# A change to a kernel

A Trainium2 kernel in raw Bass. Each change is traced through the code before it is run; then its result is given, and at the end why.

## The inputs

From the reference program:

~~~python
D_MODEL = 1024
BATCH = 1
SEQ = 256
DEPTH = 2
DEC_BATCH = 1
DEC_SEQ = 256
PAST_LEN = 128
N_EVEN = (DEPTH + 1) // 2
N_ODD = DEPTH // 2
ALPHA = (2.0 * DEPTH) ** 0.25
BETA = (8.0 * DEPTH) ** -0.25
LN_EPS = 1e-5
D_FF = 2816
CONV_W = 4
CONV_PAD_LEFT = 2
ML_WIDTH = D_MODEL
ML_HEADS = 4
ML_DH = ML_WIDTH // ML_HEADS
ML_QKV_BLOCK = 4
ML_NBLK = ML_WIDTH // ML_QKV_BLOCK
ML_CHUNK = 128
LRU_WIDTH = D_MODEL
LRU_BLOCKS = 16
LRU_BDIM = LRU_WIDTH // LRU_BLOCKS
LRU_C = 8.0
HG_HEADS = 8
HG_DH = 128
HG_WIDTH = HG_HEADS * HG_DH
HG_CHUNK = 16
RET_HEADS = 4
RET_DK = 256
RET_DV = 256
RET_QK_WIDTH = RET_HEADS * RET_DK
RET_WIDTH = RET_HEADS * RET_DV
RET_CHUNK = 128
ROPE_BASE = 10000.0
EVEN_SIZES = [ML_WIDTH, ML_WIDTH, LRU_WIDTH, LRU_WIDTH]
ODD_SIZES = [HG_WIDTH] * 5 + [RET_QK_WIDTH, RET_QK_WIDTH, RET_WIDTH, RET_WIDTH]
EVEN_IN = sum(EVEN_SIZES)
ODD_IN = sum(ODD_SIZES)
kernel_name = 'hybrid_bidir_mlstm_rglru_hgrn2_retnet_encoder'
~~~

The reference program's inputs, by name, type and shape:

~~~text
x_prompt: float32 [1, 256, 1024]
x_sample: float32 [1, 256, 1024]
ffn_a_w_in: float32 [2, 1024, 5632]
ffn_a_w_out: float32 [2, 2816, 1024]
ffn_b_w_in: float32 [2, 1024, 5632]
ffn_b_w_out: float32 [2, 2816, 1024]
ln_g: float32 [2, 3, 1024]
ln_b: float32 [2, 3, 1024]
ev_w_in: float32 [1, 1024, 4096]
ev_w_out: float32 [1, 2048, 1024]
ml_conv_w: float32 [1, 4, 1024]
ml_conv_b: float32 [1, 1024]
ml_wq: float32 [1, 256, 4, 4]
ml_wk: float32 [1, 256, 4, 4]
ml_wv: float32 [1, 256, 4, 4]
ml_w_ig: float32 [1, 2, 3072, 4]
ml_b_ig: float32 [1, 2, 4]
ml_w_fg: float32 [1, 2, 3072, 4]
ml_b_fg: float32 [1, 2, 4]
ml_norm_g: float32 [1, 1024]
lru_conv_w: float32 [1, 4, 1024]
lru_conv_b: float32 [1, 1024]
lru_w_a: float32 [1, 2, 16, 64, 64]
lru_b_a: float32 [1, 2, 1024]
lru_w_x: float32 [1, 2, 16, 64, 64]
lru_b_x: float32 [1, 2, 1024]
lru_lambda: float32 [1, 2, 1024]
od_w_in: float32 [1, 1024, 9216]
od_w_out: float32 [1, 2048, 1024]
hg_lb_logits: float32 [2, 1024]
hg_norm_g: float32 [1, 1024]
ret_norm_g: float32 [1, 1024]
~~~

## The kernel

This version passes the check below. Parts that the changes do not touch are left out, as marked.

~~~python
from contextlib import ExitStack
import concourse.bass as bass
import numpy as np
from concourse import mybir
F32 = mybir.dt.float32
F32R = mybir.dt.float32r
U8 = mybir.dt.uint8
ALU = mybir.AluOpType
ACT = mybir.ActivationFunctionType
P = 128
SEQS, L = 2, 256
T = SEQS * L
SB = L // P
NB = SEQS * SB
D = 1024
KD = D // P
FF = 2816
FT = FF // P
KH = FT // 2
DEPTH = 2
# ... lines 21 to 27 stand in the diff
EV_SLOTS, OD_SLOTS = 5 * KD, 10 * KD
NH = 4
HT = 2
HG = 8
LEVELS = 7
# ... lines 33 to 53 left out
def build(nc, a):
    off = [(nc.sbuf_base + 63) // 64 * 64]
    def at(name, shape, dt, where):
        return nc.alloc_sbuf_tensor_at(name, shape, dt, offset=where)
# ... lines 58 to 62 left out
    def sb(name, shape, dt=F32, area=off):
        t = at("sb_" + name, shape, dt, area[0])
# ... lines 65 to 85 left out
    raw = sb("raw", [P, 2, D])
    wh = sb("wh", [P, 2, D], F32R)
    wl = sb("wl", [P, 2, D], F32R)
# ... lines 89 to 103 left out
    h_at = fa[0]
    h = sb("h", [P, 2, KH, T], F32R, fa)
    tsum = [at(f"sb_tsum{n}", [P, KQ4, L], F32, h_at + ((n // 2) * KH + KH - 4 + 2 * (n % 2)) * T * 4) for n in range(4)]
    lt_at = free + 2 * FT * T * 4
# ... lines 108 to 113 left out
    lt = at("sb_lt", [P, 4, T], F32, lt_at)
# ... lines 115 to 118 left out
    wgp = sb("wgp", [P, KD, 4 * NH, 4], F32, ca)
    wgr = sb("wgr", [P, 2, KD, 4 * NH], F32, ca)
    wkr = sb("wkr", [P, KD, 4, 4], F32, ca)
    assert ca[0] <= h_at
    A_AT = ((0, 1, 2, 3), (8, 9, 10, 11))
# ... lines 124 to 129 stand in the diff
    def groups(i):
        p = i % 2
        return (src[:, A_AT[p][A11]:A_AT[p][A11] + 1, :], two(S2, S3), two(A_AT[p][A12], S1), two(A_AT[p][A22], S4))
# ... lines 133 to 139 stand in the diff
    yB = ma[0]
    yhB = sb("yhB", [P, KD, T], F32R, ma)
    ylB = sb("ylB", [P, KD, T], F32R, ma)
    q_all = at("sb_q_all", [P, KD, T], F32, free)
    k_all = at("sb_k_all", [P, KD, T], F32, free + KD * T * 4)
    tmp = ma[0]
    va = [tmp]
    vT = sb("vT", [P, NB, D], F32, va)
    e0 = [ev_area[0] - 4 * T * 4]
    thT = at("sb_thT", [P, SB, ROWS], F32, e0[0] + 2048)
    den = at("sb_den", [P, SB, 4], F32, e0[0] + 3072)
    rden = at("sb_rden", [P, SB, 4], F32, e0[0] + 3072 + 64)
# ... lines 152 to 182 left out
    gst = at("sb_gst", [P, KD, T], F32, yB + KD * T * 4)
    vst = at("sb_vst", [P, KD, NB, P], F32, yB)
# ... lines 185 to 225 left out
    with ExitStack() as ctx:
# ... lines 227 to 232 left out
        hi_done, lo_done, w_used = sem("hi_done"), sem("lo_done"), sem("w_used")
# ... lines 234 to 245 left out
        silu_done, glu_done, h_done = sem("silu_done"), sem("glu_done"), sem("h_done")
        a_in, a22_in = [sem("a_in0"), sem("a_in1")], [sem("a22_in0"), sem("a22_in1")]
        s13_done, s2_done, s4_done = sem("s13_done"), sem("s2_done"), sem("s4_done")
# ... lines 249 to 252 left out
        t_sum, t_hi, t_lo = sem("t_sum"), sem("t_hi"), sem("t_lo")
# ... lines 254 to 288 left out
        stages_ffn = [n0 for kind, n0, _ in stages if kind == "ffn"]
# ... lines 290 to 320 left out
        class Slot:
            def __init__(self, n0, i, per, j, home=None):
                self.half, self.par = n0 // 2 + (per // 2) * i + j // 2, j % 2
                self.n = 2 * self.half + self.par
                self.raw, self.wh, self.wl = home[self.par] if home else (t[:, self.par, :] for t in (raw, wh, wl))
# ... lines 326 to 333 stand in the diff
        def loads(fi, i):
            return 16 * ((NS + 1 - i % 2) // 2 * fi + i // 2 + 1)
        def last_of(c, p):
            i = CHUNKS[c][1] - 1
            return i if i % 2 == p else i - 1
# ... lines 339 to 345 left out
        def _(sync):
# ... lines 347 to 349 left out
                sync.dma_start(sl.raw[:, 0:kt * P], w).then_inc(raw_in[sl.par], 16)
            def stream(w, first, n, kt, n0, begun=0):
                with sync.Fori(begun // 2, n // 2) as i:
                    for j in range(2):
                        load(slot_of(w, first + 2 * i + j), kt, Slot(n0, i, 2, j))
# ... lines 355 to 362 stand in the diff
                    after = None
                if after:
                    sync.wait_ge(hi_done, after.n + 3)
                    sync.wait_ge(lo_done, after.n + 3)
                else:
                    sync.wait_ge(lo_s[2], G - 1)
                at_ = A_AT[p][0]
                sync.dma_start(src_c[:, at_ * T:(at_ + 3) * T], w[:, 0:3 * T]).then_inc(a_in[p], 16)
                if not after:
                    sync.wait_ge(lo_s[3], G - 1)
                sync.dma_start(src_c[:, (at_ + 3) * T:(at_ + 4) * T], w[:, 3 * T:4 * T]).then_inc(a22_in[p], 16)
            def ffn(fi, n0, begun):
                def fs(f):
                    return ffn_slot(n0, f)
                def plain(f):
# ... lines 378 to 387 stand in the diff
                        sync.dma_start(t[:], a[name]).then_inc(const_in, 16)
                    sync.dma_start(con[:], a["con"][:, 0:NC - P]).then_inc(const_in, 16)
                for c, (i0, i1) in enumerate(CHUNKS):
                    for i in range(i0, i1):
                        pair_in(fi, i)
                    for j in range(2):
                        sync.wait_ge(lo_s[2], NS * fi + last_of(c, j) + 1)
                        out((OUT0, OUT1)[c] + j)
                    if c == 0:
                        for f in range(OUT0 + 2, OUT1):
# ... lines 398 to 411 left out
            sync.dma_start(raw[:, 0, 0:D // 2], first[:, 0:D // 2]).then_inc(first_in, 16)
            sync.dma_start(raw[:, 0, D // 2:D], first[:, D // 2:D]).then_inc(raw_in[0], 16)
# ... lines 414 to 419 left out
            for j in range(2, 4):
                load(slot_of(a["w_in"], j), KD, ffn_slot(0, j))
            for kind, n0, fi in stages:
                if kind == "ffn":
                    ffn(fi, n0, 4 if n0 == 0 else 0)
                elif kind == "even":
                    def slot(j):
                        load(slot_of(a["w_ev"], j), KD, Slot(n0, 0, 2, j))
                    for t in range(KD):
# ... lines 429 to 435 left out
                        if t == 0:
                            sync.wait_ge(w_used, n0 + 2)
# ... lines 438 to 449 left out
                else:
                    for j in range(4):
                        load(slot_of(a["w_od"], j), KD, Slot(n0, 0, 2, j))
                    sync.wait_ge(w_used, n0 + 2)
                    sync.dma_start(odc[:], a["odc"]).then_inc(late_in, 16)
                    stream(a["w_od"], 0, OD_SLOTS, KD, n0, begun=4)
                    stream(a["w_odo"], 0, KD, KD, n0 + OD_SLOTS)
            for q in range(SEQS):
                m = SEQS * (len(stages) - 1) + q
                for k in range(KD):
                    if q == 1:
                        sync.wait_ge(x_act, len(BY_ACT) * m + k + 1)
                    elif k in BY_ACT:
# ... lines 463 to 468 left out
        def _(pool):
            pool.sem_inc(lo_done, 2)
            def lo(kt, sl):
                pool.wait_ge(hi_done, sl.n + 3)
                n = kt * P
                pool.tensor_tensor(sl.wl[:, 0:n], sl.raw[:, 0:n], sl.wh[:, 0:n].bitcast(F32),
                                   ALU.subtract).then_inc(lo_done, 1)
            def los(n, kt, n0, last, begun=False, ln=None, where=None):
                if begun:
                    lo(kt, Slot(n0, 0, 2, 2))
                with pool.Fori(int(begun), n // 2 - 1) as i:
                    for j in range(1, 3):
                        lo(kt, Slot(n0, i, 2, j, where))
                lo(kt, Slot(n0, n // 2 - 1, 2, 1, where))
                if last:
                    if ln is not None:
                        pool.wait_ge(sq_done, KD * ln + KD - 2)
                    if where:
                        pool.wait_ge(lo_done, Slot(n0, n // 2 - 1, 2, 1).n + 3)
                    lo(last, Slot(n0, n // 2 - 1, 2, 2))
            def low_of_x(n, q, tiles):
                g = SEQS * n + q
                for k in tiles:
# ... lines 492 to 494 left out
                    pool.tensor_tensor(xl[:, k, part(q)], x[:, k, part(q)], xh[:, k, part(q)].bitcast(F32),
                                       ALU.subtract).then_inc(xl_pool, 1)
            def centre(ln, q=0):
# ... lines 498 to 500 left out
                for k in SUB_POOL:
                    pool.tensor_tensor(x[:, k, part(q)], x[:, k, part(q)], mean,
                                       ALU.subtract).then_inc(sub_pool, 1)
            for q in range(SEQS):
                low_of_x(0, q, LOW_POOL)
            for st, (kind, n0, fi) in enumerate(stages):
                more = st < len(stages) - 1
                if kind == "ffn":
                    pool.wait_ge(lo_done, n0 + OUT0 + 2)
                    for f in range(OUT0, OUT1 + 1):
                        lo(KH, ffn_slot(n0, f))
                    los(KD, KH, n0 + OUT1, KD if more else 0, ln=st, where=OUT_HOME)
                elif kind == "even":
                    for j in range(2, 5):
                        lo(KD, Slot(n0, 0, 2, j))
# ... lines 516 to 526 left out
                    lo(KD, Slot(n0, 0, 2, EV_POOL))
                    with pool.Fori((EV_POOL + 1) // 2, EV_SLOTS // 2 - 1) as i:
                        for j in range(2):
                            lo(KD, Slot(n0, i, 2, j))
                    for j in range(EV_SLOTS - 2, EV_SLOTS + 1):
                        lo(KD, Slot(n0, 0, 2, j))
                    los(KD, KD, n0 + EV_SLOTS, KD if more else 0, ln=st)
                else:
                    los(OD_SLOTS, KD, n0, KD, begun=True)
# ... lines 536 to 545 left out
        def _(pe):
            pe.sem_inc(w_used, 2)
            def proj_late(bank, kt, sl, rh, rl, between=()):
# ... lines 549 to 559 left out
                mm.then_inc(w_used, 1)
            def proj(bank, kt, sl, rh, rl, start=True, stop=True, ks=None):
# ... lines 562 to 571 left out
                if end == kt:
                    mm.then_inc(w_used, 1)
# ... lines 574 to 577 left out
            def of_x(bank, sl, ks=None):
                proj(bank, KD, sl, x_h, x_l, ks=ks)
            def of_x_late(bank, sl):
                proj_late(bank, KD, sl, x_h, x_l)
            def pair(banks, sls, n, rest=None):
# ... lines 583 to 636 left out
                first_low(KD - 1).then_inc(w_used, 1)
# ... lines 638 to 641 left out
                mm.then_inc(w_used, 1)
            def first_pair():
# ... lines 644 to 701 left out
                mm.then_inc(w_used, 1)
# ... lines 703 to 706 left out
                mm.then_inc(w_used, 1)
            def product(p, i, fi, bank, start, first=False):
                G, b, t_ = NS * fi + i, BLOCK[p], {5: T1, 7: T3, 6: T2, 4: T4}.get(p)
                pe.wait_ge(hi_s[GROUP[p]], G + 1)
                pe.wait_ge(lo_s[GROUP[p]], G + 1)
                if first and t_ is not None:
                    pe.wait_ge(t_lo, 4 * fi + t_ + 1)
                out = ps[:, bank, 0:L]
# ... lines 715 to 722 left out
                    pe.matmul(out, w_l, x_h_, start=False, stop=False, skip_group_check=True)
                    mm = pe.matmul(out, w_h, x_l_, start=False, stop=k == KQ4 - 1,
                                   skip_group_check=True)
                if p in p_mm:
                    mm.then_inc(p_mm[p], 1)
# ... lines 728 to 736 stand in the diff
                    product(1, i, fi, 4 + 2 * (i % 2), True)
                def p4(i):
                    pe.wait_ge(seed2, NS * fi + i + 1)
                    product(4, i, fi, 4 + 2 * (i % 2), False, i == 0)
                def p3(i):
                    pe.wait_ge(c22, NS * fi + i + 1)
                    product(3, i, fi, 2 * (i % 2) + 1, False)
                def p6(i):
# ... lines 745 to 751 stand in the diff
                    product(7, i, fi, 5 + 2 * (i % 2), True, i == 0)
                def p2(i):
                    pe.wait_ge(seed1, NS * fi + i + 1)
                    product(2, i, fi, 2 * (i % 2), False)
                def p5(i):
                    pe.wait_ge(seed2, NS * fi + i + 1)
                    product(5, i, fi, 2 * (i % 2) + 1, False, i == 0)
                for i in range(i0, i1):
                    p1(i)
                    if i > i0:
                        p4(i - 1)
                        p3(i - 1)
                        p6(i)
                        p7(i)
                    else:
                        p7(i)
                        p6(i)
                    p2(i)
                    p5(i)
                p4(i1 - 1)
                p3(i1 - 1)
# ... lines 773 to 776 left out
            def ffn_in(fi, n0, st, rest):
                def fs(f):
                    return ffn_slot(n0, f)
                pe.wait_ge(glu_done, FT * fi + 2)
                if st == 0:
# ... lines 782 to 788 stand in the diff
                    if m == 0:
                        pe.wait_ge(c21, NS * fi + last_of(0, 0) + 1)
                    elif m == 1:
                        pe.wait_ge(e_out, NS * fi + last_of(0, 0) + 1)
                    else:
                        pe.wait_ge(half_out, KD * fi + m - 1)
                    if m == 0:
                        pe.wait_ge(h_done, FT * fi + KH - 1)
                        proj(4, KH, fs(OUT0), h_h, h_l, ks=(0, KH - 1))
                        pe.wait_ge(h_done, FT * fi + KH)
                        proj(4, KH, fs(OUT0), h_h, h_l, ks=(KH - 1, KH))
                    else:
                        proj(4 + m % 2, KH, fs(OUT0 + m), h_h, h_l)
                seven(fi, *CHUNKS[1])
                pe.wait_ge(c21, NS * fi + last_of(1, 0) + 1)
                pe.wait_ge(e_out, NS * fi + last_of(1, 0) + 1)
            def out_phase(ln, n0, kt, rh, rl, late, where=None):
                def tiles(i, first=False):
                    for b in range(2):
                        pe.wait_ge(y_done, YN * ln + (2 if first else 2 * i + b + 1))
                        proj(4 + b, kt, Slot(n0, i, 2, b, where), rh(first and b == 0), rl,
                             ks=(0, kt - late) if first else None)
                    if first:
                        for b in range(2):
                            proj(4 + b, kt, Slot(n0, i, 2, b, where), rh(b == 0), rl, ks=(kt - late, kt))
# ... lines 814 to 817 left out
                for b in range(2):
                    pe.wait_ge(y_done, YN * ln + b + 3)
                    proj_late(4 + b, kt, Slot(n0, 1, 2, b, where), rh(False), rl, {2: centre} if b == 0 else {})
# ... lines 821 to 824 left out
                proj(4, kt, Slot(n0, last, 2, 0, where), rh(False), rl)
                def half(q, first, end):
                    sl = Slot(n0, last, 2, 1, where)
# ... lines 828 to 835 left out
                def sums(q, bank, src, start):
                    return pe.matmul(ps[:, bank[q], part(q)], cn("mean_d"), src[:, part(q)], start=start, stop=not start)
# ... lines 838 to 845 left out
                sl = Slot(n0, last, 2, 1, where)
# ... lines 847 to 858 left out
                half(1, 4, kt).then_inc(w_used, 1)
# ... lines 860 to 862 left out
            def head_var(c, bank, src):
                pe.wait_ge(rsq_done, c + 1)
                pe.wait_ge(hv_done, c + 1)
                pe.matmul(ps[:, bank, :], cn("mean_256"), src, start=True, stop=True).then_inc(hvar_mm, 1)
# ... lines 867 to 1029 left out
            def odd(n0, st, rest):
# ... lines 1031 to 1144 left out
                def scores(r, bank):
                    for q in range(SEQS):
                        for sb_ in range(SB):
                            for z in range(HT):
                                o = q * L + sb_ * P
                                mm = pe.matmul(ps[:, bank + q, sb_ * L:(sb_ + 1) * L], rk[:, r % 2, z, o:o + P],
                                               rq[:, r % 2, z, q * L:(q + 1) * L], start=z == 0, stop=z == HT - 1)
                    mm.then_inc(rqk_mm, 1)
                def values(r, bank):
                    pe.wait_ge(ratt_done, r + 1)
                    for z in range(HT):
                        for q in range(SEQS):
                            for sb_ in range(SB):
                                mm = pe.matmul(ps[:, bank + z, q * L:(q + 1) * L], vst[:, HT * r + z, q * SB + sb_, :],
# ... lines 1159 to 1205 left out
            for st, (kind, n0, fi) in enumerate(stages):
                if kind == "ffn":
# ... lines 1208 to 1211 left out
                    def ffn_y(fresh):
                        def tile(k):
                            if fresh and k in (0, KH - 1):
                                pe.wait_ge(h_done, FT * (fi + 1) - (k == 0))
                            return h_h(k)
                        return tile
                    rest = out_phase(st, n0 + OUT1, KH, ffn_y, h_l, 1, OUT_HOME)
# ... lines 1219 to 1236 left out
        def _(act):
            def split(kt, sl, free_at=None):
                act.wait_ge(raw_in[sl.par], 16 * (sl.half + 1))
                act.wait_ge(w_used, sl.n + 1 if free_at is None else free_at)
                act.activation(sl.wh[:, 0:kt * P], sl.raw[:, 0:kt * P], ACT.Copy).then_inc(hi_done, 1)
            def ln_and_exp():
                act.preload_act_table_set("natural_log_exp_and_others")
            def used(sl):
                act.wait_ge(w_used, sl.n + 3)
# ... lines 1246 to 1257 left out
            def ffn(fi, n0, nxt, ln):
                def fs(f):
                    return ffn_slot(n0, f)
                def silu_plain(j, bank):
                    used(fs(2 * j))
                    act.wait_ge(glu_done, FT * fi + j + 1)
                    act.activation(sg[:, j % 2, :], ps[:, bank, :], ACT.Silu).then_inc(silu_done, 1)
# ... lines 1265 to 1271 stand in the diff
                        if g in (0, 2):
                            act.wait_ge(a_in[p], count)
                        if g == 1:
                            act.wait_ge(s2_done, G + 1)
                        elif g == 2:
                            act.wait_ge(s13_done, G + 1)
                        elif g == 3:
                            act.wait_ge(a22_in[p], count)
                            act.wait_ge(s4_done, G + 1)
                        if i == i0:
                            used(fs(last_slot - 1 + g // 2))
                        elif g == 0:
                            act.wait_ge(p_mm[1], G)
                        elif g == 1:
                            act.wait_ge(p_mm[6], G)
                            act.wait_ge(p_mm[7], G)
                        elif g == 2:
                            act.wait_ge(p_mm[5], G)
                        else:
                            act.wait_ge(p_mm[3], G)
                        lo_, hi_at = GROUP_AT[g]
                        act.activation(hi[:, lo_:hi_at, :], groups(i)[g], ACT.Copy).then_inc(hi_s[g], 1)
                    def copy1(i):
                        act.wait_ge(p_mm[1], NS * fi + i + 1)
                        if i in (0, 1):
                            act.wait_ge(glu_done, FT * fi + i + 3)
# ... lines 1298 to 1303 left out
                    def copy_e(i):
                        G, p = NS * fi + i, i % 2
                        act.wait_ge(p_mm[7], G + 1)
                        if G >= 2:
                            act.wait_ge(c21, G - 1)
                            act.wait_ge(c22, G - 1)
                        act.activation(e_s[:, p, :], ps[:, 5 + 2 * p, 0:L], ACT.Copy).then_inc(e_out, 1)
                    def silu(i):
                        j, p = tile_of(i), i % 2
                        act.wait_ge(p_mm[3], NS * fi + i + 1)
                        act.wait_ge(glu_done, FT * fi + j + 1)
                        act.activation(sg[:, j % 2, :].rearrange("p (s t) -> p s t", s=SEQS),
                                       ps[:, 2 * p:2 * p + 2, 0:L], ACT.Silu).then_inc(silu_done, 1)
                    def high(i):
                        j = tile_of(i)
                        act.wait_ge(glu_done, FT * fi + j + 3)
                        act.activation(h[:, 0, j % KH, :], hf[:, j % 2, :], ACT.Copy).then_inc(hh_done, 1)
                    split_hi(0, i0)
                    split_hi(1, i0)
                    if plain:
# ... lines 1324 to 1330 stand in the diff
                            silu(i - 1)
                        split_hi(3, i)
                        copy2(i)
                        if i > i0:
                            high(i - 1)
                        copy_e(i)
                        if i < i1 - 1:
                            split_hi(1, i + 1)
                    act.wait_ge(p_mm[7], NS * fi + i1)
                    split(KH, fs(outs_))
                    silu(i1 - 1)
                    high(i1 - 1)
                    act.wait_ge(p_mm[3], NS * fi + i1)
# ... lines 1344 to 1358 stand in the diff
                if ln == 0:
                    constants()
                out_splits(n0 + OUT1, KH, nxt, ln, 2, OUT_HOME)
            def out_splits(n0, kt, nxt, ln, begun=1, where=None):
                def squares(k):
# ... lines 1364 to 1367 left out
                for j in range(begun, 5):
                    split(kt, Slot(n0, 0, 2, j, where))
# ... lines 1370 to 1373 left out
                with act.Fori(2, KD // 2 - 1) as i:
                    for j in range(1, 3):
                        split(kt, Slot(n0, i, 2, j, where))
                        squares(2 * i + j - 2)
                split(kt, Slot(n0, KD // 2 - 1, 2, 1, where))
                squares(KD - 3)
                if nxt:
                    split(KD, Slot(n0, KD // 2 - 1, 2, 2))
                squares(KD - 2)
            def layer_norm(ln):
# ... lines 1384 to 1402 left out
                def tile(q, k):
# ... lines 1404 to 1411 left out
                    elif more:
# ... lines 1413 to 1426 left out
                if more:
                    split(KD, Slot(stages[ln + 1][1], 0, 2, 1))
# ... lines 1429 to 1448 left out
            def even(n0):
# ... lines 1450 to 1491 left out
                def gates(t, which=(0, 1)):
                    for g in which:
# ... lines 1494 to 1523 left out
                early = (1, 2)
# ... lines 1525 to 1714 left out
            act.activation(wh[:, 0, 0:D // 2], raw[:, 0, 0:D // 2], ACT.Copy).then_inc(first_hi, 1)
            act.wait_ge(raw_in[0], 16)
            act.activation(wh[:, 0, D // 2:D], raw[:, 0, D // 2:D], ACT.Copy).then_inc(hi_done, 1)
            for q in range(SEQS):
                for k in range(KD):
                    act.wait_ge(x_in[q][k // 2], 16)
                    act.activation(xh[:, k, part(q)], x[:, k, part(q)], ACT.Copy).then_inc(xh_done, 1)
                    if q == 1 and k == 1:
                        split(KD, Slot(0, 0, 2, 1))
            for st, (kind, n0, fi) in enumerate(stages):
# ... lines 1725 to 1727 left out
                elif kind == "even":
# ... lines 1729 to 1735 left out
        def _(dve):
            steps = [0]
            def step(ins, n=None):
                steps[0] += 1
                ins.then_inc(step_done, 1)
                dve.wait_ge(step_done, steps[0] + loop[0])
            loop = [0]
            class passes:
                def __init__(self, var, n, per):
                    self.var, self.n, self.per = var, n, per
                def __enter__(self):
                    loop[0], self.at = self.per * self.var, steps[0]
                def __exit__(self, *_):
                    assert steps[0] - self.at == self.per, (steps[0] - self.at, self.per)
                    steps[0] += self.per * (self.n - 1)
                    loop[0] = 0
            def constants():
# ... lines 1753 to 1756 left out
                dve.tensor_tensor(lb[:, 0, :], l0, lb[:, 2, :], ALU.subtract)
                dve.tensor_tensor(lb[:, 1, :], l1, lb[:, 2, :], ALU.subtract).then_inc(prep_d, 1)
# ... lines 1759 to 1778 left out
            def ffn(fi, n0, st):
                def fs(f):
                    return ffn_slot(n0, f)
                def lo(f):
                    sl = fs(f)
                    dve.wait_ge(lo_done, sl.n + 2)
                    dve.wait_ge(hi_done, sl.n + 3)
                    dve.tensor_tensor(sl.wl[:, 0:D], sl.raw[:, 0:D], sl.wh[:, 0:D].bitcast(F32),
                                      ALU.subtract).then_inc(lo_done, 1)
                def t_low(n):
                    dve.wait_ge(t_hi, 4 * fi + n + 1)
                    dve.tensor_tensor(tt[:, 1, n, :, :], tsum[n][:], tt[:, 0, n, :, :].bitcast(F32),
                                      ALU.subtract).then_inc(t_lo, 1)
                def plain(j, bank):
                    dve.wait_ge(silu_done, FT * fi + j + 1)
                    dve.wait_ge(w_used, fs(2 * j + 1).n + 3)
                    if j >= 2:
                        dve.wait_ge(h_done, FT * fi + j - 1)
                    dve.scalar_tensor_tensor(hf[:, j % 2, :], sg[:, j % 2, :], 0.5, ps[:, bank, :], ALU.mult,
                                             ALU.mult).then_inc(glu_done, 1)
                    dve.wait_ge(glu_done, FT * fi + j + 3)
                    h_j = h[:, 0, j % KH, :]
                    step(dve.tensor_copy(h_j, hf[:, j % 2, :]))
                    dve.tensor_tensor(h[:, 1, j % KH, :], hf[:, j % 2, :], h_j.bitcast(F32),
                                      ALU.subtract).then_inc(h_done, 1)
                def s13(i):
                    p, G = i % 2, NS * fi + i
                    if G:
                        dve.wait_ge(lo_s[2], G)
                        dve.wait_ge(lo_s[1], G)
                    count = loads(fi, i)
                    dve.wait_ge(a_in[p], count)
                    dve.wait_ge(a22_in[p], count)
                    A = A_AT[p][0]
                    dve.tensor_tensor(src[:, S3:S1 + 1, :], src[:, A + A21:A + A21 + 1, :].to_broadcast([P, 2, T]),
                                      src[:, A + A11:A + A22 + 1:A22 - A11, :], ALU.add).then_inc(s13_done, 1)
                def s2(i):
                    dve.wait_ge(s13_done, NS * fi + i + 1)
                    if NS * fi + i:
                        dve.wait_ge(s4_done, NS * fi + i)
                    dve.tensor_tensor(src[:, S2, :], src[:, S1, :], src[:, A_AT[i % 2][A11], :],
                                      ALU.add).then_inc(s2_done, 1)
                def s4(i):
                    dve.wait_ge(s2_done, NS * fi + i + 1)
                    if NS * fi + i:
                        dve.wait_ge(lo_s[3], NS * fi + i)
                    dve.tensor_tensor(src[:, S4, :], src[:, S2, :], src[:, A_AT[i % 2][A12], :],
                                      ALU.add).then_inc(s4_done, 1)
                def split_low(g, i):
                    dve.wait_ge(hi_s[g], NS * fi + i + 1)
                    a_, b_ = GROUP_AT[g]
                    dve.tensor_tensor(low[:, a_:b_, :], groups(i)[g], hi[:, a_:b_, :].bitcast(F32),
                                      ALU.subtract).then_inc(lo_s[g], 1)
                def up_second(i):
                    G, p = NS * fi + i, i % 2
                    dve.wait_ge(p_mm[5], G + 1)
                    dve.wait_ge(e_out, G + 1)
                    dve.wait_ge(glu_done, FT * fi + tile_of(i) + 1)
                    dve.tensor_tensor(up[:, p, L:T], ps[:, 2 * p + 1, 0:L], e_s[:, p, :], ALU.add).then_inc(c22, 1)
                def up_first(i):
                    G, p = NS * fi + i, i % 2
                    dve.wait_ge(p_mm[4], G + 1)
                    dve.tensor_tensor(up[:, p, 0:L], ps[:, 4 + 2 * p, 0:L], e_s[:, p, :], ALU.add).then_inc(c21, 1)
                def glu(i):
                    G, p, j = NS * fi + i, i % 2, tile_of(i)
                    dve.wait_ge(silu_done, FT * fi + j + 1)
                    dve.wait_ge(c21, G + 1)
                    dve.wait_ge(c22, G + 1)
                    dve.wait_ge(h_done, FT * fi + j - 1)
                    dve.scalar_tensor_tensor(hf[:, j % 2, :], sg[:, j % 2, :], -0.5, up[:, p, :], ALU.mult,
                                             ALU.mult).then_inc(glu_done, 1)
                def h_low(i):
                    j = tile_of(i)
                    dve.wait_ge(hh_done, NS * fi + i + 1)
                    dve.tensor_tensor(h[:, 1, j % KH, :], hf[:, j % 2, :], h[:, 0, j % KH, :].bitcast(F32),
                                      ALU.subtract).then_inc(h_done, 1)
                def half_add(m):
# ... lines 1856 to 1873 stand in the diff
                            up_first(i - 1)
                        if i < i1 - 1:
                            s13(i + 1)
                            s2(i + 1)
                        if i > i0:
                            glu(i - 1)
                        split_low(3, i)
                        if i > i0:
                            h_low(i - 1)
                        if i < i1 - 1:
                            split_low(1, i + 1)
                    up_second(i1 - 1)
                    up_first(i1 - 1)
                    glu(i1 - 1)
                    h_low(i1 - 1)
                if st == 0:
                    dve.wait_ge(xh_done, SEQS * KD)
                else:
                    dve.wait_ge(x_act, len(BY_ACT) * SEQS * st)
# ... lines 1893 to 1917 stand in the diff
                s2(CHUNKS[1][0])
                half_add(KD - 2)
                seven(*CHUNKS[1])
            def residual(ln, n0):
# ... lines 1922 to 1925 left out
                for k in range(2):
                    dve.wait_ge(w_used, done(0, k))
# ... lines 1928 to 1930 left out
                dve.tensor_tensor(x[:, 0, :], x[:, 0, :], c, ALU.subtract)
                step(dve.tensor_tensor(x[:, 1, :], x[:, 1, :], c, ALU.subtract))
# ... lines 1933 to 1936 left out
                def from_c(x_k):
                    return dve.tensor_tensor(x_k, x_k, c, ALU.subtract)
                def add(x_k, b, used):
                    dve.wait_ge(w_used, used)
# ... lines 1941 to 1962 left out
            def layer_norm(ln, slots):
                more = ln < len(stages) - 1
                own_, zero = KD - len(SUB_POOL), ps[:, VAR_BANK[0], part(1)]
                def last(q):
# ... lines 1967 to 1969 left out
                    else:
                        dve.wait_ge(w_used, slots + 2)
                    dve.tensor_tensor(x7, x7, ps[:, 5 - q, part(q)], ALU.add).then_inc(y_done, 1)
                def variance(q):
# ... lines 1974 to 1978 left out
                    dve.scalar_tensor_tensor(lt[:, 3, part(q)], ps[:, VAR_BANK[q], part(q)], EPS, lt[:, 0, part(q)],
                                             ALU.add, ALU.subtract).then_inc(var_in, 1)
                def sub(q, k):
# ... lines 1982 to 1984 left out
                    elif k == 0 and more:
                        dve.wait_ge(msq_done, SEQS * ln + 2)
                    elif k == 0:
                        dve.wait_ge(mean_ev, ln + 2)
                    dve.tensor_tensor(x_k, x_k, ps[:, MEAN_BANK[q], part(q)], ALU.subtract).then_inc(sub_done, 1)
# ... lines 1990 to 2029 left out
            def low_of_x(n, q, k):
# ... lines 2031 to 2034 left out
                dve.tensor_tensor(xl[:, k, part(q)], x[:, k, part(q)], xh[:, k, part(q)].bitcast(F32),
                                  ALU.subtract).then_inc(xl_dve, 1)
            def head_eps(c, bank, r):
                dve.wait_ge(hvar_mm, c + 1)
                dve.tensor_scalar(r, ps[:, bank, :], EPS, None, ALU.add).then_inc(hvar_in, 1)
            def head_norm(c, v, r, g, tile, z_, yh, yl):
                dve.wait_ge(hrstd_done, 2 * c + 2)
                step(dve.tensor_tensor(v, v, r[:, None, :].to_broadcast([P, HT, T]), ALU.mult))
                for z in range(HT):
                    ins = dve.scalar_tensor_tensor(v[:, z, :], v[:, z, :], vc(g, tile + z), z_[:, z, :], ALU.mult,
                                                   ALU.mult)
                step(ins)
                y_h = yh[:, bass.ds(tile, HT), :]
                step(dve.tensor_copy(y_h, v))
                dve.tensor_tensor(yl[:, bass.ds(tile, HT), :], v, y_h.bitcast(F32),
                                  ALU.subtract).then_inc(mix_done, 1)
# ... lines 2051 to 2053 left out
            def conv(src, dst, w, b, t):
                for j in range(4):
                    wj = vc(w, KD * j + t)
                    if j:
                        ins = dve.scalar_tensor_tensor(dst[:], src[:, :, j:j + L], wj, dst[:], ALU.mult, ALU.add)
                    elif b:
                        ins = dve.tensor_scalar(dst[:], src[:, :, 0:L], wj, vc(b, t), ALU.mult, ALU.add)
                    else:
                        ins = dve.tensor_scalar(dst[:], src[:, :, 0:L], wj, None, ALU.mult)
                    if j < 3:
                        step(ins)
                return ins
            def even(n0):
# ... lines 2067 to 2075 left out
                def scans(t):
                    for q in range(SEQS):
                        c = slice(q * L, (q + 1) * L)
                        dve.tensor_tensor_scan(ix[:, 0, c], la[:, 0, c], root[:, 0, c], 0.0, ALU.mult, ALU.add)
                        ins = dve.tensor_tensor_scan(ix[:, 1, c][:, ::-1], la[:, 1, c][:, ::-1],
                                                     root[:, 1, c][:, ::-1], 0.0, ALU.mult, ALU.add)
                    ins.then_inc(scan_done, 1)
                    dve.wait_ge(scan_done, t + 1)
                def recurrent_out(t):
# ... lines 2085 to 2091 left out
                    dve.tensor_tensor(ylB[:, t, :], out[:], yhB[:, t, :].bitcast(F32),
                                      ALU.subtract).then_inc(mix_done, 1)
# ... lines 2094 to 2104 left out
                def lo(j):
                    sl = Slot(n0, 0, 2, j)
                    if j == 5:
                        dve.wait_ge(lo_done, sl.n + 2)
                    dve.wait_ge(hi_done, sl.n + 3)
                    dve.tensor_tensor(sl.wl[:, 0:D], sl.raw[:, 0:D], sl.wh[:, 0:D].bitcast(F32), ALU.subtract).then_inc(lo_done, 1)
# ... lines 2111 to 2148 left out
                def scan(dst, d0, d1, op0, op1):
                    for d in range(2):
# ... lines 2151 to 2153 left out
                        ins = dve.tensor_tensor_scan(way(dst[r, :]), d0(r, way), way(d1[r, :]), 0.0, op0, op1)
# ... lines 2155 to 2157 left out
                dve.scalar_tensor_tensor(gi[:], ps[0:ROWS, 4, 0:L], gb[0:ROWS, 0:1], g2[:], ALU.add,
                                         ALU.subtract).then_inc(g_done, 1)
# ... lines 2160 to 2172 left out
                def early_out(f):
                    n = ev_at(f"f{f}")
                    dve.wait_ge(w_used, Slot(n0, 0, 2, n).n + 3)
# ... lines 2176 to 2184 left out
                for h in range(NH):
                    for d, E in enumerate((Ef, Eb)):
                        dve.wait_ge(mb_mm, 4 * h + 3 + d)
                        for q in range(SEQS):
# ... lines 2189 to 2195 left out
                            ins = dve.scalar_tensor_tensor(E[:, q, L:L + P], ps[:, 2 + d, o:o + P], part,
                                                           tri[:, m:m + P], ALU.add, ALU.min)
                        ins.then_inc(t_done, 1)
# ... lines 2199 to 2201 left out
                    for d, E in enumerate((Ef, Eb)):
# ... lines 2203 to 2207 left out
                        ins = dve.tensor_reduce(den[:, d, 2 * d:2 * d + 2], E[:, :, L:L + P], mybir.AxisListType.X,
# ... lines 2209 to 2215 left out
                    for q in range(SEQS):
                        dve.tensor_scalar(att[:, q, 0, :], Eb[:, q, 0:L], r(1, 0, q), None, ALU.mult)
                        ins = dve.tensor_scalar(att[:, q, 1, :], Ef[:, q, 0:L], r(0, 1, q), None, ALU.mult)
                    step(ins)
                    for q in range(SEQS):
                        dve.scalar_tensor_tensor(att[:, q, 0, 0:P], Ef[:, q, L:L + P], r(0, 0, q), att[:, q, 0, 0:P],
                                                 ALU.mult, ALU.add)
                        ins = dve.scalar_tensor_tensor(att[:, q, 1, P:L], Eb[:, q, L:L + P], r(1, 1, q),
                                                       att[:, q, 1, P:L], ALU.mult, ALU.add)
                    ins.then_inc(att_done, 1)
# ... lines 2226 to 2239 left out
            def odd(n0):
# ... lines 2241 to 2260 left out
                def out_of(h):
# ... lines 2262 to 2265 left out
                    dve.tensor_tensor(ylA[:, h, :], ho[:], yhA[:, h, :].bitcast(F32),
                                      ALU.subtract).then_inc(mix_done, 1)
# ... lines 2268 to 2272 left out
                def value_centre(r):
                    for z in range(HT):
                        v = vst[:, HT * r + z, :, :]
                        ins = dve.tensor_tensor(v, v, vmean[:, :, None].to_broadcast([P, NB, P]), ALU.subtract)
# ... lines 2277 to 2317 left out
                def rope(r, bank, dst, done, j):
                    dve.wait_ge(w_used, Slot(n0, 0, 2, j).n + 3)
                    t1, t2 = seqs(ps[:, bank, :]), seqs(ps[:, bank + 1, :])
                    co, si = (v[:, None, :].to_broadcast([P, SEQS, L]) for v in (cos, sin))
                    for k, (t_, v) in enumerate(((t1, co), (t2, si), (t1, si), (t2, co))):
                        ins = dve.tensor_tensor(seqs(rt[:, k, :]), t_, v, ALU.mult)
# ... lines 2324 to 2327 left out
                def early_out(r, z):
                    dve.wait_ge(w_used, Slot(n0, 0, 2, od_ret(r, 4 + z) if r < NH - 1 else od_ret(r, z)).n + 3)
# ... lines 2330 to 2338 left out
                def ret(r):
                    c, more = NH + r, r < NH - 1
                    dve.wait_ge(rqk_mm, r + 1)
                    for st in range(SB):
                        o = 2 * L + 3 * P * r + P * (1 - st)
                        at = 4 if r == 0 else 6
                        ins = dve.tensor_tensor(ratt[:, :, st, :], ps[:, at:at + 2, st * L:(st + 1) * L],
                                                odc[:, None, o:o + L].to_broadcast([P, SEQS, L]), ALU.mult)
                    ins.then_inc(ratt_done, 1)
# ... lines 2348 to 2367 left out
            def first_lows():
                def lo(par, c0, c1, done):
                    c = slice(c0, c1)
                    dve.tensor_tensor(wl[:, par, c], raw[:, par, c], wh[:, par, c].bitcast(F32),
                                      ALU.subtract).then_inc(done, 1)
# ... lines 2373 to 2383 left out
            dve.sem_inc(glu_done, 2)
# ... lines 2385 to 2437 left out
def _layout(v):
# ... lines 2439 to 2472 left out
    f, at = odo[0::2], 5 + 7 * HG - 1
# ... lines 2474 to 2515 left out
~~~

## The check

Each version is built for the chip and then run in the instruction-level simulator with its race detector on. The run must end, and the outputs must be finite and agree with the reference within bounds. A version can fail by a data race, a semaphore race, a deadlock, NaN or inf, wrong values, a read of memory that it has not written, or a refusal by the build. The simulator fills memory that was never written with NaN and refuses most reads of bytes that still belong to an earlier tile. The race detector takes semaphore waits and drains, with what follows from them, as order. Queue order serves between TensorE's matmuls and transposes, except in the row-tile case below; on another engine it does not order a compute instruction's write after an earlier compute instruction's read, whatever the distance. It also counts as data races, when nothing orders them, two engines on one PSUM bank and 32-partition quadrant, reads included; two matmuls from different row tiles of one tiling mode into one bank and quadrant; and two Pool instructions in which different Q7 cores both read or both write the same 16 partitions, the cores being counted from each operand's start partition. A wait on an engine's compute instruction covers its earlier compute instructions. Most reads of SBUF or PSUM bytes last written under another tensor's name are refused, padding included.

## Change 1, to the kernel above

~~~diff
--- before.py
+++ after.py
@@ -21,7 +21,7 @@
 ALPHA = (2.0 * DEPTH) ** 0.25
 EPS = 1e-5
 KQ4 = KD // 2
-PLAIN = 3
+PLAIN = 2
 CHUNKS = ((0, KH - PLAIN), (KH - PLAIN, FT - PLAIN))
 NS = FT - PLAIN
 OUT0, OUT1 = 2 * PLAIN, 2 * PLAIN + KD
@@ -124,6 +124,7 @@
     A11, A21, A12, A22 = range(4)
     S2, S3, S1, S4 = range(4, 8)
     src_c, hi_c, low_c = (t[:].rearrange("p b c -> p (b c)") for t in (src, hi, low))
+    raw_h = at("sb_raw_h", [P, 2, D], F32, h_at + 3 * T * 4)
     def two(a, b):
         v = src[:, a:b + 1:b - a, :] if b > a else src[:, a:b - 1:b - a, :]
         return v
@@ -133,7 +134,7 @@
     GROUP_AT = ((0, 1), (1, 3), (3, 5), (5, 7))
     BLOCK = {1: 0, 6: 1, 7: 2, 2: 3, 5: 4, 4: 5, 3: 6}
     GROUP = {1: 0, 6: 1, 7: 1, 2: 2, 5: 2, 4: 3, 3: 3}
-    T1, T3, T2, T4 = range(4)
+    T3, T2, T1, T4 = range(4)
     ma = [free]
     yhA = sb("yhA", [P, KD, T], F32R, ma)
     ylA = sb("ylA", [P, KD, T], F32R, ma)
@@ -326,8 +327,9 @@
         def home(raw0, raw1):
             return ((src_c[:, raw0 * T:], hi_c, low_c), (src_c[:, raw1 * T:], hi_c[:, 4 * T:], low_c[:, 4 * T:]))
         OUT_HOME = home(0, 8)
+        IN_HOME = ((raw_h[:, 0, :], hi_c, low_c), (raw_h[:, 1, :], hi_c[:, 4 * T:], low_c[:, 4 * T:]))
         def ffn_slot(n0, f):
-            where = None if f < 2 else home(0, 2) if f < 4 else home(8, 10) if f < OUT0 else OUT_HOME
+            where = None if f < 2 else IN_HOME if f < OUT0 else OUT_HOME
             return Slot(n0, f // 2, 2, f % 2, where)
         def tile_of(i):
             return i + PLAIN
@@ -355,8 +357,10 @@
             def pair_in(fi, i):
                 G, p = NS * fi + i, i % 2
                 w = slot_of(a["w_s"], G)
+                if i == 1:
+                    sync.wait_ge(w_used, ffn_slot(stages_ffn[fi], 1).n + 3)
                 if i in (0, 1):
-                    after = ffn_slot(stages_ffn[fi], 3 + 2 * i)
+                    after = ffn_slot(stages_ffn[fi], 1)
                 elif i in (CHUNKS[1][0], CHUNKS[1][0] + 1):
                     after = ffn_slot(stages_ffn[fi], OUT1 - 2 + i % 2)
                 else:
@@ -378,10 +382,9 @@
                     load(slot_of(a["w_in"], OUT0 * fi + f), KD, fs(f))
                 def out(f):
                     load(slot_of(a["w_out"], 2 * KD * fi + f - OUT0), KH, fs(f))
-                for f in range(begun, 4):
-                    plain(f)
-                for f in (4, 5):
-                    sync.wait_ge(w_used, fs(f - 4).n + 3)
+                for f in range(begun, OUT0):
+                    if f == 2:
+                        sync.wait_ge(w_used, n0 + 2)
                     plain(f)
                 if fi == 0:
                     for t, name in ((vec, "vec"), (w4, "w4"), (gb, "gb"), (sel, "sel")):
@@ -728,9 +731,7 @@
             def seven(fi, i0, i1):
                 def p1(i):
                     G = NS * fi + i
-                    if i == 1:
-                        pe.wait_ge(glu_done, FT * fi + 2 + 3)
-                    elif i == CHUNKS[1][0]:
+                    if i == CHUNKS[1][0] + 1:
                         pe.wait_ge(half_out, KD * fi + KD - 1)
                     if i > 1:
                         pe.wait_ge(c21, G - 1)
@@ -745,7 +746,7 @@
                     pe.wait_ge(seed1, NS * fi + i + 1)
                     product(6, i, fi, 4 + 2 * (i % 2), False, i == 0)
                 def p7(i):
-                    if i == CHUNKS[1][0]:
+                    if i == CHUNKS[1][0] + 1:
                         pe.wait_ge(half_out, KD * (fi + 1))
                     if i > 1:
                         pe.wait_ge(e_out, NS * fi + i - 1)
@@ -782,7 +783,7 @@
                     first_pair()
                 else:
                     pair((0, 1), (fs(0), fs(1)), st, rest)
-                for f, bank in ((2, 2), (3, 3), (4, 6), (5, 7)):
+                for f, bank in ((2, 2), (3, 3)):
                     of_x_late(bank, fs(f))
                 seven(fi, *CHUNKS[0])
                 for m in range(KD):
@@ -1265,7 +1266,7 @@
                 def hi_t(n):
                     act.wait_ge(t_sum, 4 * fi + n + 1)
                     act.activation(tt[:, 0, n, :, :], tsum[n][:], ACT.Copy).then_inc(t_hi, 1)
-                def seven(i0, i1, last_slot, outs_, plain=None):
+                def seven(i0, i1, last_slot, outs_, plain=None, early=None, later=None):
                     def split_hi(g, i):
                         G, p = NS * fi + i, i % 2
                         count = loads(fi, i)
@@ -1324,7 +1325,11 @@
                         silu_plain(*plain)
                     for i in range(i0, i1):
                         split_hi(2, i)
+                        if i == i0 and early:
+                            early()
                         copy1(i)
+                        if i == i0 and later:
+                            later()
                         if i < i1 - 1:
                             split_hi(0, i + 1)
                         if i > i0:
@@ -1344,15 +1349,10 @@
                     split(KH, fs(outs_ + 1))
                 for f in (2, 3):
                     split(KD, fs(f), n0 + 2)
-                hi_t(T1)
                 hi_t(T3)
                 silu_plain(0, 0)
                 hi_t(T2)
-                hi_t(T4)
-                split(KD, fs(4))
-                silu_plain(1, 2)
-                split(KD, fs(5))
-                seven(*CHUNKS[0], OUT0 - 1, OUT0, (2, 6))
+                seven(*CHUNKS[0], OUT0 - 1, OUT0, (1, 2), lambda: hi_t(T1), lambda: hi_t(T4))
                 for f in range(OUT0 + 2, OUT1):
                     split(KH, fs(f))
                 seven(*CHUNKS[1], OUT1 - 1, OUT1)
@@ -1856,18 +1856,28 @@
                     dve.wait_ge(w_used, fs(OUT0 + m).n + 3)
                     dve.scalar_tensor_tensor(x[:, m, :], x[:, m, :], ALPHA, ps[:, 4 + m % 2, :], ALU.mult,
                                              ALU.add).then_inc(half_out, 1)
-                def seven(i0, i1, plain_=None):
+                def seven(i0, i1):
                     split_low(0, i0)
                     split_low(1, i0)
-                    if i0:
+                    if i0 == 0:
+                        split_low(2, 0)
+                        t_sums(T1, T4)
+                        t_low(T1)
+                        s4(0)
+                        t_low(T4)
+                        split_low(0, 1)
+                        split_low(3, 0)
+                        plain(1, 3)
+                        s13(1)
+                        s2(1)
+                        split_low(1, 1)
+                    else:
                         half_add(KD - 1)
-                    for i in range(i0, i1):
+                    for i in range(max(i0, 1), i1):
                         if i > i0:
                             up_second(i - 1)
                         s4(i)
                         split_low(2, i)
-                        if i == i0 and plain_:
-                            plain(*plain_)
                         if i < i1 - 1:
                             split_low(0, i + 1)
                         if i > i0:
@@ -1893,25 +1903,28 @@
                     dve.wait_ge(x_dve, len(BY_DVE) * SEQS * st)
                 b11, b12 = x[:, 0:KQ4, part(0)], x[:, 0:KQ4, part(1)]
                 b21, b22 = x[:, KQ4:KD, part(0)], x[:, KQ4:KD, part(1)]
+                def t_sums(*which):
+                    for n in which:
+                        if n == T1:
+                            ins = dve.tensor_tensor(tsum[T1][:], b11, b12, ALU.subtract)
+                        elif n == T3:
+                            ins = dve.tensor_tensor(tsum[T3][:], b22, b12, ALU.subtract)
+                        elif n == T2:
+                            dve.wait_ge(t_sum, 4 * fi + T3 + 1)
+                            ins = dve.scalar_tensor_tensor(tsum[T2][:], tsum[T3][:], -1.0, b11, ALU.mult, ALU.subtract)
+                        else:
+                            dve.wait_ge(t_sum, 4 * fi + T2 + 1)
+                            ins = dve.scalar_tensor_tensor(tsum[T4][:], tsum[T2][:], -1.0, b21, ALU.mult, ALU.subtract)
+                        ins.then_inc(t_sum, 1)
                 lo(2)
-                dve.tensor_tensor(tsum[T1][:], b11, b12, ALU.subtract).then_inc(t_sum, 1)
-                dve.tensor_tensor(tsum[T3][:], b22, b12, ALU.subtract).then_inc(t_sum, 1)
+                t_sums(T3, T2)
                 lo(3)
-                dve.wait_ge(t_sum, 4 * fi + 2)
-                dve.scalar_tensor_tensor(tsum[T2][:], tsum[T3][:], -1.0, b11, ALU.mult, ALU.subtract).then_inc(t_sum, 1)
-                dve.wait_ge(t_sum, 4 * fi + 3)
-                dve.scalar_tensor_tensor(tsum[T4][:], tsum[T2][:], -1.0, b21, ALU.mult, ALU.subtract).then_inc(t_sum, 1)
-                t_low(T1)
                 t_low(T3)
                 plain(0, 1)
                 t_low(T2)
-                t_low(T4)
-                lo(4)
-                plain(1, 3)
                 s13(0)
                 s2(0)
-                lo(5)
-                seven(*CHUNKS[0], (2, 7))
+                seven(*CHUNKS[0])
                 for m in range(KD - 2):
                     half_add(m)
                 s13(CHUNKS[1][0])
~~~

### Trace

1. The diff, hunk by hunk.
   - `PLAIN = 2`: with KD=8, FT=22, KH=11 this gives CHUNKS ((0,9),(9,20)), NS=20, OUT0=4, OUT1=12.
   - `raw_h`: a new SBUF name over four T-blocks of `h`, starting at block 3.
   - T order becomes T3, T2, T1, T4, which changes the `tsum`, `tt` and `t_lo` indices.
   - `IN_HOME`: raw for f=2,3 moves to `raw_h`; high and low parts stay in `hi_c`, `low_c`.
   - `pair_in`: i=0,1 wait on the split of slot 1, and i=1 also on `w_used`.
   - `ffn` on sync: f=2 waits `w_used` n0+2; loads 4 and 5 go.
   - PE: the half_out waits move to i=CHUNKS[1][0]+1, the i==1 glu wait goes, and the banks 6 and 7 projections go.
   - ACT: T1 and T4 splits become `early` and `later`.
   - DVE: `seven` gets an unrolled trip 0, and `t_sums` is new.

2. `raw_h` bytes. A T-block is 2048 B. `raw_h` is 8192 B, so h blocks 3..6. The `tsum` tiles take blocks 7,8 / 9,10 / 18,19 / 20,21. Plain tiles j=0,1 write h blocks 0,1 and 11,12. The first later writer is tile j=3 (i=1) through `high(1)`. That waits `glu_done` ≥ FT*fi+6, a DVE increment after `lo(2)` and `lo(3)` on the same engine, so those reads are covered. The DMA writes the bytes under the name `sb_raw_h`, and ACT and DVE read them under it. This closes within the ffn.

3. `raw_h` at fi=1. The DMA for f=2 waits `w_used` ≥ n0+2, which means every slot of the earlier stages has been consumed. Whether `lt` (at free plus 44 blocks) or another layer norm buffer lies on h blocks 3..6 depends on the omitted lines 89-103 and 108-118. This stays open, and the verdict does not use it.

4. PSUM with two plain tiles. Plain tile 0 uses banks 0,1 and tile 1 uses banks 2,3, matching `plain(0, 1)`, `plain(1, 3)`, `silu_plain(0, 0)` and `(1, 2)`. `product(1, 1, ...)` opens bank 6 and `p7(1)` bank 7, and no projection uses those banks in this phase any more, so the dropped i==1 wait has no partner there. `copy1(1)` waits `glu_done` ≥ FT*fi+4, meaning both plain tiles have been read. This closes.

5. Banks at the chunk seam. `half_add(m)` reads bank 4+m%2. Trip i=9 uses banks 6 and 7; trip 10 uses banks 4 and 5. `p1(10)` waits half_out ≥ KD*fi+7, so m=6 on bank 4 has been read. `p7(10)` waits KD*(fi+1), so m=7 on bank 5 has been read. The new constant `CHUNKS[1][0] + 1` fits the parity.

6. Could the new order deadlock?
   - DVE calls `t_sums(T3, T2)` and later `t_sums(T1, T4)`, so `t_sum` counts 1,2,3,4 agree with index n+1.
   - ACT: `split_hi(2,0)` waits `s13_done` ≥ 1, `a_in[0]` and slot 3 used, all of which come earlier. `early` then waits `t_sum` ≥ 3, which DVE supplies after `split_low(2, 0)`.
   - `copy1(0)` needs p_mm[1], and `p1(0)` needs only group 0. `later` needs `t_sum` 4. `split_hi(0, 1)` belongs to trip 0 and feeds `split_low(0, 1)`.
   - `split_hi(3,0)` needs `s4_done` ≥ 1, which DVE issues before `split_low(0, 1)`. `split_hi(1,1)` needs `s2_done` ≥ 2, supplied after `plain(1, 3)`; that waits `silu_done` ≥ 2, from before the ACT loop.
   - PE `p5(0)` needs `t_lo` ≥ 3, which is T1, after `split_low(2, 0)`. `p4(0)` needs 4.
   - No cycle appears in the printed lines.

7. Waits for source blocks 0..3 and 8..11, pairs 0 and 1. Pair 0 goes to blocks 0..3 once slot 1 is split. ACT's split of slot 1 waits `w_used` ≥ n0+2, so PE reads of the earlier stage's slots are complete. Pair 1 goes to blocks 8..11 and waits `w_used` ≥ n0+4. The raws of f=2,3 no longer live there, so these loads meet no reader of those raws.

8. Pair 2 reuses blocks 0..3. Which readers of pair 0 does its wait cover? At fi=0, i=2 gives G=2, p=0 and `after = None`. The lines are `sync.wait_ge(lo_s[2], G - 1)`, i.e. lo_s[2] ≥ 1, then `sync.dma_start(src_c[:, at_ * T:(at_ + 3) * T], ...)`. That writes blocks 0, 1, 2, which are A11, A21, A12. Only block 3 (A22) waits `lo_s[3]`.
   - A11: read by group 0, `s13(0)`, `s2(0)`. On DVE all precede `split_low(2, 0)`, and the ACT read is covered by the `hi_s[0]` wait in `split_low(0,0)`.
   - A21: read by `s13(0)`, covered.
   - A12: read by ACT group 2, covered by `hi_s[2]`. It is also read by `s4(0)`: `src[:, S4, :], src[:, S2, :], src[:, A_AT[i % 2][A12], :]`, which is block 2.

9. Where is `s4(0)` now? Before the change each trip ran `s4(i)` and then `split_low(2, i)`, so the increment of `lo_s[2]` covered the s4 read. The new trip 0 runs `split_low(2, 0)`, `t_sums(T1, T4)`, `t_low(T1)`, `s4(0)`. The value lo_s[2] = 1 is therefore reached with the s4 read of block 2 still ahead. The DMA of pair 2 may write block 2 from then on.

10. Does something else order that DMA after `s4(0)`? Sync's earlier waits are hi_done and lo_done of slot 1 and w_used of slot 1, all reached before trip 0 of the groups. The `lo_s[3]` wait comes after the three-block DMA has been issued. `a_in` and `a22_in` are increments by the DMA and hold nothing back. `s4(0)` itself waits only `s2_done`, and at G=0 nothing more. DVE spends two sums and `t_low(T1)`, which waits on ACT's `t_hi`, before s4. The Trainium skill's DMA page puts a needed wait on the issuing sequencer before dispatch, and here that wait names a count that does not include s4. The DMA write and the DVE read of src block 2 are unordered on every schedule, at fi=0 and again at fi=1 (lo_s[2] ≥ 21).

11. Later trips. For i ≥ 1 the loop keeps `s4(i)` before `split_low(2, i)`, so pair 3 (lo_s[2] ≥ 2, trip 1) and onwards are covered. The out loads wait `last_of(0,0)+1` = 9 and 8, also covered. Only trip 0 lost the order.

12. Weighing. The deadlock, PSUM and chunk-seam questions close, and the layout under `raw_h` at fi=1 is open but comes later. The certain fault is the write-after-read hazard on A12: pair 2's DMA against `s4(0)`. The race detector works from semaphore order, so it should report this in the first ffn whatever the timing. The forecast is a data race.

Verdict before the run: it fails with a data race (chance of passing: 4 in 100).

### Result

The version failed with a data race.

~~~text
RaceCondition: Single-core race (core 0)
READ(sb_src_71) without proper synchronization with prior op WRITE(sb_src_71) that updates s_a_in0 to 32, but this READ only waited on s_a_in0 >= 16. The prior op is SDMA packets on HWDGE queue of SP (qSPDynamicHW) engines 0,1,2,3,4,5,6,7,8,9,10,11,12,13,14,15 (#22 on engine 0).
Prior Instruction I-184 :  SP DMACopy wait:S[s_lo_s2]>=1 out=[dt.float32@sb_src_71_set:[[6144, 128], [1, 1536]]] in=[dt.float32@w_s_set+524288:[[2048, 128], [1, 1536]]] queue=qSPDynamicHW mode=Copy oob_is_err=True cce_op=AluOpType.bypass single_packet=False ant_dge_precooked=True  update:S[s_a_in0]+=16
Current Instruction I-23548 : DVE TensorTensor wait:S[s_s2_done]>=1 out=[dt.float32@sb_src_71_set+3584:[[6144, 128], [1, 512]]] in=[dt.float32@sb_src_71_set+2048:[[6144, 128], [1, 512]], dt.float32@sb_src_71_set+1024:[[6144, 128], [1, 512]]] op=AluOpType.add  update:S[s_s4_done]++1
~~~

## Trying a fix

Steps 8 to 10 already found this fault. The prior write, I-184, is pair 2's DMA, released by `s_lo_s2` >= 1, to elements 0 to 1535; the current read, I-23548, is `s4(0)`, whose second input at 1024 is block 2. Sync must count `s4_done`; the new DVE order can then stay.

~~~diff
--- before.py
+++ after.py
@@ -371,4 +371,5 @@
                 else:
                     sync.wait_ge(lo_s[2], G - 1)
+                    sync.wait_ge(s4_done, G - 1)
                 at_ = A_AT[p][0]
                 sync.dma_start(src_c[:, at_ * T:(at_ + 3) * T], w[:, 0:3 * T]).then_inc(a_in[p], 16)
~~~

For pair G the last reader of the same blocks is trip G-2, whose `s4` brings `s4_done` to G-1, so the DMA now follows that read. `s4(0)` needs no load from pair 2 on, so no cycle appears. Later trips already ran `s4` first and lose nothing. What remains is a second fault behind this one, chiefly whether the bytes of `raw_h` are free in the second ffn, which rests on left-out lines. Chance of passing: 77 in 100.

The patched version passed the check.

The pass confirms that the missing order was the one on `s4(0)`; the patched version was not run on a chip. The patch cures the fault and keeps the change's DVE order. It gives up only pair 2's three-block load starting before `s4(0)` ends, in each ffn.

## Why change 1 failed

The deciding rule is in the check's text: semaphore waits and drains, with what follows from them, are the order that counts between sync's DMA and the DVE read.

A chip could be harmed too: with nothing holding the DMA back until `s4(0)` has read, `s4(0)` can add pair 2's A12 into S4.

The trace in hindsight. The forecast was right, by the real cause. Steps 8 to 10 decided it and hold against the message. The fi=1 figure also recounts: G=22, wait 21. Step 3 rested on left-out lines and stayed open. The patched version keeps `raw_h` at the same place and passed, which settles that doubt for the check, as it does the deadlock and bank questions of steps 4 to 6. The trace named no second fault.

To carry over. When a reordering changes which instructions stand before the one whose semaphore count frees a buffer, list every reader of each refilled block and check that the refill is still ordered after it, by that count or by another wait.
